# A change to a kernel

A Trainium2 kernel in Tile for eight cores. Each change is traced through the code before it is run; then its result is given, and at the end why.

## The inputs

From the reference program:

~~~python
D_MODEL = 1024
BATCH = 1
SEQ = 1024
DEPTH = 1
HEAD_DIM = 64
NA_HEADS = 8
NA_WIDTH = NA_HEADS * HEAD_DIM
NA_KH = 8
NA_KW = 16
GRID_W = 64
SWA_Q_HEADS = 8
SWA_KV_HEADS = 2
SWA_WIDTH = SWA_Q_HEADS * HEAD_DIM
SWA_KV_WIDTH = SWA_KV_HEADS * HEAD_DIM
SWA_WINDOW = 128
SWA_BLOCK = 128
ROPE_THETA = 10000.0
MIX_WIDTH = NA_WIDTH + SWA_WIDTH
LN_EPS = 1e-5
MASK_VALUE = -1e30
SECTION_WIDTHS = (NA_WIDTH, NA_WIDTH, NA_WIDTH, NA_WIDTH, SWA_WIDTH, SWA_KV_WIDTH, SWA_KV_WIDTH, SWA_WIDTH)
IN_WIDTH = sum(SECTION_WIDTHS)
SPLIT_POINTS = tuple(sum(SECTION_WIDTHS[:i + 1]) for i in range(len(SECTION_WIDTHS) - 1))
DEEPNORM_ALPHA = (2.0 * DEPTH) ** 0.25
DEEPNORM_BETA = (8.0 * DEPTH) ** -0.25
kernel_name = "hymba_natten_swa_deepnorm_encoder"
_drawn_inputs = setup_float32
def setup_float32(seed: int = 0) -> dict:
    key = jax.random.key(0)
    k_x, k_in, k_rpb, k_sink, k_out, k_g, k_b = jax.random.split(key, 7)
    x = jax.random.normal(k_x, (BATCH, SEQ, D_MODEL), jnp.float32)
    col_scale = jnp.concatenate([
        jnp.ones((2 * NA_WIDTH,), jnp.float32),
        jnp.full((NA_WIDTH,), DEEPNORM_BETA, jnp.float32),
        jnp.ones((NA_WIDTH + SWA_WIDTH + SWA_KV_WIDTH,), jnp.float32),
        jnp.full((SWA_KV_WIDTH,), DEEPNORM_BETA, jnp.float32),
        jnp.ones((SWA_WIDTH,), jnp.float32),
    ])
    w_in = jax.random.normal(k_in, (DEPTH, D_MODEL, IN_WIDTH), jnp.float32) * (D_MODEL ** -0.5) * col_scale
    rel_pos_bias = 0.02 * jax.random.normal(k_rpb, (DEPTH, NA_HEADS, 2 * NA_KH - 1, 2 * NA_KW - 1), jnp.float32)
    sink_logits = 0.5 * jax.random.normal(k_sink, (DEPTH, SWA_Q_HEADS), jnp.float32)
    w_out = jax.random.normal(k_out, (DEPTH, MIX_WIDTH, D_MODEL), jnp.float32) * (MIX_WIDTH ** -0.5) * DEEPNORM_BETA
    ln_gain = 1.0 + 0.02 * jax.random.normal(k_g, (DEPTH, D_MODEL), jnp.float32)
    ln_bias = 0.02 * jax.random.normal(k_b, (DEPTH, D_MODEL), jnp.float32)
    return {"x": x, "w_in": w_in, "rel_pos_bias": rel_pos_bias, "sink_logits": sink_logits,
            "w_out": w_out, "ln_gain": ln_gain, "ln_bias": ln_bias}
def setup_float32(seed=0):
    import zlib
    import numpy as np
    out = dict(_drawn_inputs(seed))
    spreads = {}
    factors = {'rel_pos_bias': 64.0, 'sink_logits': 64.0, 'ln_gain': 7.316, 'ln_bias': 7.415}
    for name, (base, spread) in spreads.items():
        noise = np.random.default_rng([zlib.crc32(name.encode()), seed]).standard_normal(out[name].shape)
        drawn = base * np.exp(spread * noise) if base else spread * noise
        out[name] = __import__('jax').numpy.asarray(drawn.astype(out[name].dtype))
    for name, factor in factors.items():
        out[name] = (out[name] * factor).astype(out[name].dtype)
    return out
def setup_inputs():
    return {k: jnp.asarray(v).astype(jnp.bfloat16) for k, v in setup_float32(0).items()}
~~~

## The kernel

This version passes the check below.

~~~python
import ml_dtypes
import numpy as np
from concourse import mybir, bass
from concourse.libnrt import ArmIdentity
from concourse.kernels.custom_comms.operand import get_peer_info
PA = {ArmIdentity(k, n=128).logical: ArmIdentity(k, n=128).pa for k in range(128)}
DT = mybir.dt.bfloat16
F32 = mybir.dt.float32
ACTF = mybir.ActivationFunctionType
OP = mybir.AluOpType
ALPHA = 2.0 ** 0.25
NEG = -1e30
KS = [0, 8, 24, 40]
KWID = [24, 32, 32, 24]
def input_shard_spec():
    return {
        "x": (None, ("core_a", "core_b", "hbm"), None),
        "rel_pos_bias": (None, ("core_a", "core_b", "hbm"), None, None),
        "sink_logits": (None, ("core_a", "core_b", "hbm")),
    }
def bf(a):
    return np.ascontiguousarray(np.asarray(a, np.float32)).astype(ml_dtypes.bfloat16)
def edge_masks():
    rm = np.full((128, 2, 12), NEG, np.float32)
    cms = []
    for p in range(128):
        for h in range(2):
            r0 = min(max(8 * h + p // 16 - 4, 0), 8)
            for kr in range(12):
                if r0 <= kr + 4 * h < r0 + 8:
                    rm[p, h, kr] = 0.0
    for b in (0, 1, 3):
        m = np.full((128, KWID[b]), NEG, np.float32)
        for p in range(128):
            c0 = min(max(16 * b + p % 16 - 8, 0), 48)
            for j in range(KWID[b]):
                if c0 <= KS[b] + j < c0 + 16:
                    m[p, j] = 0.0
        cms.append(m)
    return np.concatenate([rm.reshape(128, 24)] + cms, 1)
def swa_mask():
    q = np.arange(128)[:, None]
    j = np.arange(128)[None, :]
    prev = np.where(j >= q, 0.0, NEG)
    nxt = np.where(j <= q, 0.0, NEG)
    return np.concatenate([prev, np.zeros((128, 128)), nxt], 1)
def rope_tables():
    inv = 10000.0 ** (-np.arange(0, 64, 2) / 64.0)
    ang = inv[:, None] * np.arange(1024)[None, :]
    cos, sin = np.cos(ang), np.sin(ang)
    return np.concatenate([cos, cos], 0), np.concatenate([sin, sin], 0)
def rot_matrix():
    m = np.zeros((64, 64), np.float32)
    for d in range(32):
        m[d + 32, d] = -1.0
        m[d, d + 32] = 1.0
    return m
def consts():
    rot = rot_matrix()
    eye = np.eye(64, dtype=np.float32)
    cols = [np.concatenate([rot, rot], 0)]
    for mat in (eye, rot):
        for h in range(2):
            m = np.zeros((128, 128), np.float32)
            m[64 * h:64 * h + 64, 0:64] = mat
            m[64 * h:64 * h + 64, 64:128] = mat
            cols.append(m)
    cols.append(swa_mask())
    return np.concatenate(cols, 1)
def kernel(tc, ins, outs):
    nc = tc.nc
    x, w, wo = ins["x"], ins["w_in"], ins["w_out"]
    out = outs[0]
    cosv, sinv = rope_tables()
    cpack = consts()
    NCP = cpack.shape[1]
    c_em = nc.inline_tensor(bf(edge_masks()), name="c_em")
    c_pack = nc.inline_tensor(bf(cpack), name="c_pack")
    c_qtab = nc.inline_tensor(bf(np.concatenate([sinv, cosv], 0)), name="c_qtab")
    kt = np.zeros((128, 8, 256), np.float32)
    for r in range(8):
        kt[:, r, 0:128] = np.tile(cosv[:, r * 128:(r + 1) * 128], (2, 1))
        kt[:, r, 128:256] = np.tile(sinv[:, r * 128:(r + 1) * 128], (2, 1))
    c_ktab = nc.inline_tensor(bf(kt.reshape(128, 2048)), name="c_ktab")
    c_zero = nc.inline_tensor(bf(np.zeros((1, 264))), name="c_zero")
    kk, mm = np.arange(128)[:, None], np.arange(128)[None, :]
    comb = np.concatenate([(kk % 64 == mm % 64) / 1024.0, (kk % 32 == mm % 32) / 1024.0, np.full((128, 128), 1e-5 / 128)], 1)
    c_comb = nc.inline_tensor(comb.astype(np.float32), name="c_comb")
    scr = nc.dram_tensor("rpb_scr", [1, 768], DT)
    with tc.sbuf_pool(name="sb", bufs=1) as sb, tc.sbuf_pool(name="wk", bufs=4) as wk, \
            tc.psum_pool(name="pa", bufs=4) as pa_, tc.psum_pool(name="pb", bufs=2) as pb_, \
            tc.psum_pool(name="pc", bufs=2) as pc_, tc.manual_schedule():
        S = lambda shape, name, d=DT: sb.tile(shape, d, name=name)
        xn = [S([128, 512], f"xn{i}") for i in range(2)]
        em = S([128, 104], "em")
        cp = S([128, NCP], "cp")
        wt = [S([128, 8, 128], f"w{i}") for i in range(3)]
        wkv = S([128, 8, 256], "wkv")
        qtab = S([128, 1024], "qtab")
        ktab = S([128, 256], "ktab")
        combT = S([128, 384], "combT", F32)
        sink = S([128, 1], "sink")
        nsink = S([128, 1], "nsink", F32)
        rpbT = S([128, 512], "rpbT")
        wos = S([128, 8, 1024], "wos")
        PH = [(0, 2), (2, 1), (3, 1)]
        TK = [32 * n for _, n in PH]
        FC = [256 * n for _, n in PH]
        xres = [S([128, FC[i]], f"xres{i}") for i in range(3)]
        gbt = [S([128, 2, 512], "gb0"), S([128, 2, 256], "gb1")]
        mine = [S([128, 256], f"mine{p}") for p in range(4)]
        xTp = [S([128, 8, 256], f"xT{p}") for p in range(4)]
        kvs = S([128, 8, 192], "kvs")
        kvr = S([128, 8, 256], "kvr")
        mix = [S([128, 8, TK[i]], f"mix{i}") for i in range(3)]
        rcv = [S([128, 8, TK[i]], f"rcv{i}") for i in range(3)]
        zo = [S([128, FC[i]], f"zo{i}") for i in range(3)]
        gat = [S([128, 8, FC[i]], f"gat{i}") for i in range(3)]
        warm = S([128, 512], "warm")
        qT = S([128, 1024], "qT")
        qP = S([128, 1024], "qP")
        qS = S([128, 1024], "qS")
        kT = S([128, 1024], "kT")
        th = S([128, 1024], "th")
        G = S([128, 1024], "G")
        vE = S([128, 8, 128], "vE")
        vM = S([128, 8, 128], "vM")
        nsw = [S([128, 392], f"nsw{i}", F32) for i in range(4)]
        nc.sync.dma_start(out=xn[0][:], in_=x[0, :, 0:512])
        nc.sync.dma_start(out=xn[1][:], in_=x[0, :, 512:1024])
        pid = nc.sync.partition_id()
        pida = nc.scalar.partition_id()
        ident = S([128, 128], "ident")
        ones = S([128, 128], "ones")
        nc.gpsimd.memset(ones[:], 1.0)
        nc.gpsimd.affine_select(ident[:], ones[:], [[-1, 128]], OP.is_equal, 0.0, base=0, channel_multiplier=1)
        def wload(eng, pd, i, hf):
            c = [(0, 2048), (512, 1024), (1536, 2816)][i][hf]
            eng.dma_start(out=wt[i][:, :, hf * 64:(hf + 1) * 64],
                          in_=w[0, :, bass.ds(pd * 64 + c, 64)].rearrange("(k p) c -> p k c", p=128))
        for i in range(2):
            for hf in range(2):
                wload(nc.scalar, pida, i, hf)
        z_ap = scr[0:1, 0:1]
        nc.sync.dma_start(out=bass.AP(z_ap.tensor, z_ap.offset, [[597, 2], [1, 132]]),
                          in_=c_zero[0:1, 0:264].rearrange("o (a b) -> (o a) b", a=2))
        r_ap = ins["rel_pos_bias"][0, 0, 14:15, 0:1]
        with nc.allow_non_contiguous_dma(reason="small reversed table"):
            nc.sync.dma_start(out=scr[0, 132:597].rearrange("(a b) -> b a", b=31),
                              in_=bass.AP(r_ap.tensor, r_ap.offset, [[1, 31], [-31, 15]]))
        nc.sync.dma_start(out=em[:], in_=c_em[:])
        nc.sync.dma_start(out=sink[:], in_=ins["sink_logits"][0:1, 0:1].partition_broadcast(128))
        nc.sync.dma_start(out=wkv[:], in_=w[0, :, 2560:2816].rearrange("(k p) c -> p k c", p=128))
        s_ap = scr[0:1, 15:16]
        nc.sync.dma_start(out=rpbT[:, 0:497],
                          in_=bass.AP(s_ap.tensor, s_ap.offset, [[31, 8], [-1, 16], [1, 497]]))
        nc.sync.dma_start(out=ktab[:], in_=c_ktab[:, bass.ds(pid * 256, 256)])
        nc.sync.dma_start(out=cp[:], in_=c_pack[:])
        for hf in range(2):
            wload(nc.sync, pid, 2, hf)
        nc.sync.dma_start(out=qtab[:], in_=c_qtab[:])
        rotm = cp[64:128, 0:64]
        dup = [cp[:, 64 + 128 * i:192 + 128 * i] for i in range(4)]
        swm = cp[:, 576:960]
        RM = [em[:, 12 * h:12 + 12 * h] for h in range(2)]
        CM = {0: em[:, 24:48], 1: em[:, 48:80], 3: em[:, 80:104]}
        with tc.collective(replica_groups=[list(range(8))],
                           shared_outs=[t[:] for t in xTp] + [kvr[:, :, 64:256]] + [t[:] for t in rcv + gat], sems=11) as cc:
            sems = cc.sems
            nc.vector.memset(warm[:], 0.0)
            mhalf = S([128, 1], "mhalf", F32)
            def warmup(n):
                wps = pa_.tile([128, 512], F32, name="s")
                for _ in range(n):
                    nc.tensor.matmul(wps[:], warm[:, 0:128], warm[:], start=True, stop=True)
            warmup(4)
            for p2 in range(2):
                tp = pb_.tile([128, 1024], DT, name="tp")
                for k in range(4):
                    nc.tensor.transpose(tp[:, k * 128:(k + 1) * 128], xn[p2][:, k * 128:(k + 1) * 128], ident[:])
                for q in range(2):
                    nc.vector.tensor_copy(mine[2 * p2 + q][:], tp[:, q * 256:(q + 1) * 256])
            for p in range(4):
                inc = cc.remote_dma_broadcast_einops(xTp[p][:], mine[p][:], remote_sem=sems[p], repeat="R p f -> S p R f")
                if p == 0:
                    nc.gpsimd.memset(vE[:], 0.0)
                    nc.gpsimd.memset(vM[:], 0.0)
            nc.gpsimd.memset(qP[64:128, :], 0.0)
            nc.gpsimd.memset(mhalf[:], -0.5)
            nc.gpsimd.memset(kvr[:, :, 0:64], 0.0)
            for p in range(4):
                cc.wait_inc(sems[p], inc, acquire=[xTp[p][:]])
            warmup(8)
            def xTk(k, h):
                return xTp[k // 2][:, 4 * h:4 * h + 4, (k % 2) * 128:(k % 2) * 128 + 128]
            Bt = {}
            T1h = S([128, 2, 12, 32], "T1h")
            for h in range(2):
                st = (15 - (4 if h == 0 else 0)) * 31
                v = rpbT[:, st:st + 1]
                tv = bass.AP(v.tensor, v.offset, [v.ap[0], [-31, 12], [1, 32]])
                nc.vector.tensor_tensor(T1h[:, h], tv, RM[h].unsqueeze(2).broadcast_to([128, 12, 32]), OP.add)
            for h in range(2):
                for b in (0, 1, 3):
                    W = KWID[b]
                    j0 = 8 if b == 0 else 0
                    t = S([128, 12 * W], f"B{h}{b}")
                    nc.vector.tensor_tensor(t[:].rearrange("p (m j) -> p m j", j=W), T1h[:, h, :, j0:j0 + W],
                                            CM[b].unsqueeze(1).broadcast_to([128, 12, W]), OP.add)
                    Bt[(h, b)] = t
                Bt[(h, 2)] = Bt[(h, 1)]
            nc.vector.tensor_scalar(nsink[:], sink[:], -1.0, None, OP.mult)
            for i in range(4):
                nc.vector.tensor_copy(nsw[i][:, 384:385], nsink[:])
            kv_ = {}
            def kvproj():
                pkv = kv_["p"] = pb_.tile([128, 512], F32, name="tp")
                mk = lambda k: mine[k // 2][:, (k % 2) * 128:(k % 2) * 128 + 128]
                for k in range(8):
                    nc.tensor.matmul(pkv[:, 0:128], wkv[:, k, 0:128], mk(k), start=k == 0, stop=k == 7)
                for k in range(8):
                    nc.tensor.matmul(pkv[:, 128:256], mk(k), wkv[:, k, 128:256], start=k == 0, stop=k == 7)
                kb = kv_["kb"] = S([128, 128], "kb")
                nc.vector.tensor_copy(kb[:], pkv[:, 0:128])
                nc.scalar.copy(kvs[:, :, 0:64].rearrange("p (h g) c -> p h g c", g=4),
                               pkv[:, 128:256].rearrange("p (h c) -> p h c", h=2).unsqueeze(2).broadcast_to([128, 2, 4, 64]))
            def kvrope():
                kb = kv_["kb"]
                pr = pb_.tile([128, 512], F32, name="tp")
                for i in range(4):
                    nc.tensor.matmul(pr[:, i * 128:(i + 1) * 128], dup[i], kb[:], start=True, stop=True)
                k1 = S([128, 512], "k1")
                nc.vector.tensor_tensor(k1[:].rearrange("p (t h c) -> p t h c", t=2, h=2), pr[:].rearrange("p (t h c) -> p t h c", t=2, h=2),
                                        ktab[:].rearrange("p (t c) -> p t c", t=2).unsqueeze(2).broadcast_to([128, 2, 2, 128]), OP.mult)
                for h in range(2):
                    nc.vector.tensor_tensor(kvs[:, 4 * h:4 * h + 4, 64:192],
                                            k1[:, h * 128:(h + 1) * 128].unsqueeze(1).broadcast_to([128, 4, 128]),
                                            k1[:, 256 + h * 128:256 + (h + 1) * 128].unsqueeze(1).broadcast_to([128, 4, 128]), OP.add)
                inc = cc.remote_dma_broadcast_einops(kvr[:, :, 64:256], kvs[:], remote_sem=sems[10], rearrange="R p s f -> s p R f")
                cc.wait_inc(sems[10], inc, acquire=[kvr[:, :, 64:256]])
                loads()
            ps = [pa_.tile([128, 512], F32, name="s") for _ in range(3)] + [pc_.tile([128, 512], F32, name="o")]
            for p in range(4):
                for t in range(2):
                    for k in (2 * p, 2 * p + 1):
                        for h in range(2):
                            nc.tensor.matmul(ps[2 * t + h][:], wt[t][:, k, :], xTk(k, h), start=k == 0, stop=k == 7)
            H = [slice(0, 512), slice(512, 1024)]
            def qperm(hh):
                nc.vector.tensor_copy(qP[0:64, :].rearrange("p (b h r c) -> p h r b c", b=4, h=2, r=8)[:, hh],
                                      qT[0:64, H[hh]].rearrange("p (r b c) -> p r b c", b=4, r=8))
            def loads():
                nc.vector.tensor_copy(wos[0:1, 0, 0:1], kvs[0:1, 7, 64:65])
                for hf in range(2):
                    nc.sync.dma_start(out=wos[hf * 64:(hf + 1) * 64, :, :],
                                      in_=wo[0, hf * 512:(hf + 1) * 512, :].rearrange("(r p) f -> p r f", p=64))
                with nc.allow_non_contiguous_dma(reason="row groups"):
                    for i, (b0, nb) in enumerate(PH):
                        ng = 4 // nb
                        for cg in range(ng):
                            for rr in range(2):
                                p0 = cg * TK[i] + rr * 16 * nb
                                nc.sync.dma_start(out=xres[i][p0:p0 + 16 * nb, :],
                                                  in_=x[0, rr * 64 + 16 * b0:rr * 64 + 16 * b0 + 16 * nb, cg * FC[i]:(cg + 1) * FC[i]])
                    for t, ng in ((0, 2), (1, 4)):
                        f = 1024 // ng
                        for j, nm in enumerate(("ln_gain", "ln_bias")):
                            for cg in range(ng):
                                nc.sync.dma_start(out=gbt[t][cg * (128 // ng):(cg + 1) * (128 // ng), j, :],
                                                  in_=ins[nm][0:1, cg * f:(cg + 1) * f].partition_broadcast(128 // ng))
                nc.sync.dma_start(out=combT[:], in_=c_comb[:])
            vch = {}
            def vstrip(s):
                t = sb.tile([128, 16 * KWID[s]], DT, name=f"vS{s}")
                nc.gpsimd.tensor_copy(t[64:128, :].rearrange("p (r c) -> p r c", c=KWID[s]),
                                      kT[64:128, :].rearrange("p (r c) -> p r c", c=64)[:, :, KS[s]:KS[s] + KWID[s]])
                return t
            nc.scalar.activation(qT[:, H[0]], ps[0][:], ACTF.Copy, scale=0.125)
            nc.scalar.activation(qT[:, H[1]], ps[1][:], ACTF.Copy, scale=0.125)
            qperm(0)
            qperm(1)
            nc.vector.tensor_copy(kT[:, H[0]], ps[2][:])
            nc.scalar.copy(kT[:, H[1]], ps[3][:])
            kvproj()
            vst = {s: vstrip(s) for s in (0, 3, 1, 2)}
            def vtrans(pair):
                tp = pb_.tile([128, 1024], DT, name="tp")
                rows = 4 * KWID[pair[0]]
                dst = vE if rows == 96 else vM
                for si, s in enumerate(pair):
                    for rc in range(4):
                        o = si * 4 + rc
                        nc.tensor.transpose(tp[0:rows, o * 64:o * 64 + 64], vst[s][64:128, rc * rows:(rc + 1) * rows],
                                            ident[64:128, 64:128])
                        vch[(s, rc)] = dst[0:rows, o, :]
                nc.vector.tensor_copy(dst[0:rows, :, 0:64], tp[0:rows, 0:512].rearrange("p (o c) -> p o c", c=64))
            zp = {}
            def zproj(h, ks):
                def f():
                    if h not in zp:
                        zp[h] = pa_.tile([128, 512], F32, name="s")
                    pz = zp[h]
                    for k in ks:
                        nc.tensor.matmul(pz[:], wt[2][:, k, :], xTk(k, h), start=k == 0, stop=k == 7)
                return f
            def ztanh(h):
                nc.scalar.activation(th[:, H[h]], zp[h][:], ACTF.Tanh, scale=0.5)
            def zgate(h):
                nc.vector.scalar_tensor_tensor(G[:, H[h]], th[:, H[h]], 1.0, zp[h][:], OP.add, OP.mult)
            def qrope(h):
                rp = pa_.tile([128, 512], F32, name="s")
                nc.tensor.matmul(rp[0:64, :], rotm, qT[64:128, H[h]], start=True, stop=True)
                nc.vector.tensor_tensor(qS[0:64, H[h]], rp[0:64, :], qtab[0:64, H[h]], OP.mult)
            def qcos(h):
                nc.vector.tensor_tensor(qS[64:128, H[h]], qT[64:128, H[h]], qtab[64:128, H[h]], OP.mult)
            kg = kT[:].rearrange("p (r c) -> p r c", c=64)
            blocks = [("n", b, hh) for b in (0, 1, 2) for hh in range(2)] + [("w", n) for n in range(8)] \
                + [("n", 3, hh) for hh in range(2)]
            po = {}
            st_ = {}
            def get_po():
                if not po:
                    for hh in range(2):
                        po[hh] = pc_.tile([128, 512], F32, name="o")
                        nc.tensor.matmul(po[hh][:], warm[:, 0:128], warm[:], start=True, stop=False, skip_group_check=True)
                return po
            def do_S(i):
                bl = blocks[i]
                d = st_[i] = {}
                sp = pa_.tile([128, 512], F32, name="s")
                d["s"] = sp
                if bl[0] == "n":
                    _, b, hh = bl
                    n = 12 * KWID[b]
                    nc.tensor.matmul(sp[:, 0:n], qP[:, b * 256 + hh * 128:b * 256 + hh * 128 + 128],
                                     kg[:, 4 * hh:4 * hh + 12, KS[b]:KS[b] + KWID[b]], start=True, stop=True)
                    d["n"], d["bias"], d["chunks"] = n, Bt[(hh, b)][:], [(b, hh + c) for c in range(3)]
                    d["cw"] = 4 * KWID[b]
                else:
                    nb = bl[1]
                    lo, hi = max(nb - 1, 0), min(nb + 2, 8)
                    n = (hi - lo) * 128
                    nc.tensor.matmul(sp[:, 0:n], qS[:, nb * 128:(nb + 1) * 128], kvr[:, lo:hi, 128:256], start=True, stop=True)
                    m0 = 128 if nb == 0 else 0
                    d["n"], d["bias"], d["chunks"] = n, swm[:, m0:m0 + n], [("w", c) for c in range(lo, hi)]
                    d["cw"] = 128
            def do_ttr(i):
                d = st_[i]
                n = d["n"]
                mx = d["mx"] = wk.tile([128, 4], F32, name="mx")
                if blocks[i][0] == "w":
                    ns = nsw[i % 4]
                    lo, hi = 384 - n, 385
                    nc.vector.tensor_tensor_reduce(ns[:, lo:384], d["s"][:, 0:n], d["bias"], -1.0, nsink[:, 0:1], OP.add, OP.min, mx[:, 0:1])
                else:
                    ns = wk.tile([128, 384], F32, name="nsn")
                    lo, hi = 0, n
                    nc.vector.tensor_tensor_reduce(ns[:, 0:n], d["s"][:, 0:n], d["bias"], -1.0, 1e38, OP.add, OP.min, mx[:, 0:1])
                P = d["P"] = wk.tile([128, 400], DT, name="P")
                nc.scalar.activation(P[:, 0:hi - lo], ns[:, lo:hi], ACTF.Exp, bias=mx[:, 0:1], scale=-1.0, accum_out=mx[:, 1:2])
            def do_norm(i):
                d = st_[i]
                mx, P, n = d["mx"], d["P"], d["n"]
                nc.vector.reciprocal(mx[:, 2:3], mx[:, 1:2])
                nc.gpsimd.tensor_scalar(P[:, 0:n], P[:, 0:n], mx[:, 2:3], 0.5, OP.mult, OP.mult)
            def do_T(i):
                d = st_[i]
                P, cw, nch = d["P"], d["cw"], len(d["chunks"])
                pt = pb_.tile([128, 1024], DT, name="tp")
                for c in range(nch):
                    nc.tensor.transpose(pt[0:cw, c * 128:(c + 1) * 128], P[:, c * cw:(c + 1) * cw], ident[:])
                PT = d["PT"] = wk.tile([128, 384], DT, name="PT")
                eng = nc.vector.tensor_copy if i % 3 == 0 else nc.scalar.copy
                eng(PT[0:cw, 0:nch * 128], pt[0:cw, 0:nch * 128])
            first = {}
            def do_PV(i):
                d = st_[i]
                bl = blocks[i]
                cw, nch, PT = d["cw"], len(d["chunks"]), d["PT"]
                pos = get_po()
                if bl[0] == "n":
                    _, b, hh = bl
                    o = pos[hh][:].rearrange("p (r c) -> p r c", c=64)[:, :, 16 * b:16 * b + 16]
                    st0 = b < 2
                    lh = [vch[c] for c in d["chunks"]]
                else:
                    nb = bl[1]
                    pg = pos[nb // 4][:].rearrange("p (r c) -> p r c", c=64)
                    lh = [kvr[:, c[1], 0:128] for c in d["chunks"]]
                    r2 = 2 * (nb % 4)
                    for half in range(2):
                        o = pg[:, r2:r2 + 2, 32 * half:32 * half + 32]
                        for c in range(nch):
                            nc.tensor.matmul(o, lh[c], PT[0:cw, c * 128:(c + 1) * 128].rearrange("p (r c) -> p r c", c=64)[:, :, 32 * half:32 * half + 32],
                                             start=False, stop=False, skip_group_check=True)
                    return
                for c in range(nch):
                    nc.tensor.matmul(o, lh[c], PT[0:cw, c * 128:(c + 1) * 128], start=False, stop=False,
                                     skip_group_check=True)
            Gg = G[:].rearrange("p (r c) -> p r c", c=64)
            def gate(i):
                b0, nb = PH[i]
                for hh in range(2):
                    cs = slice(16 * b0, 16 * (b0 + nb))
                    pog = po[hh][:].rearrange("p (r c) -> p r c", c=64)
                    nc.vector.tensor_tensor(mix[i][:].rearrange("p s (rr c) -> p (s rr) c", rr=2)[:, 8 * hh:8 * hh + 8, :],
                                            pog[:, :, cs], Gg[:, 8 * hh:8 * hh + 8, cs], OP.mult)
                inc = cc.remote_dma_broadcast_einops(rcv[i][:], mix[i][:], remote_sem=sems[4 + i], rearrange="R p s f -> s p R f")
                cc.wait_inc(sems[4 + i], inc, acquire=[rcv[i][:]])
            pys = {}
            def op(i):
                py = pys[i] = pa_.tile([128, 512], F32, name="s")
                tk, fc = TK[i], FC[i]
                for R in range(8):
                    for cg in range(1024 // fc):
                        nc.tensor.matmul(py[cg * tk:(cg + 1) * tk, 0:fc], rcv[i][:, R, :], wos[:, R, cg * fc:(cg + 1) * fc],
                                         start=R == 0, stop=R == 7, skip_group_check=True, tile_position=(0, cg * tk))
            onec = S([128, 1], "onec", F32)
            nc.gpsimd.memset(onec[:], 1.0)
            def lnorm(i):
                py, fc = pys[i], FC[i]
                cm = combT[:, 0:128] if fc == 512 else combT[:, 128:256]
                gb = gbt[0] if fc == 512 else gbt[1]
                r = S([128, fc], f"r{i}", F32)
                sq = S([128, fc], f"sq{i}", F32)
                st = S([128, 8], f"st{i}", F32)
                nc.vector.scalar_tensor_tensor(r[:], xres[i][:], ALPHA, py[:, 0:fc], OP.mult, OP.add, accum_out=st[:, 0:1])
                nc.scalar.activation(sq[:], r[:], ACTF.Square, accum_out=st[:, 1:2])
                pst = pa_.tile([128, 512], F32, name="s")
                nc.tensor.matmul(pst[:, 0:2], cm, st[:, 0:2], start=True, stop=False, skip_group_check=True)
                nc.tensor.matmul(pst[:, 1:2], combT[:, 256:384], onec[:], start=False, stop=True, skip_group_check=True)
                nc.vector.tensor_copy(st[:, 2:4], pst[:, 0:2])
                nc.vector.scalar_tensor_tensor(st[:, 5:6], st[:, 2:3], st[:, 2:3], st[:, 3:4], OP.mult, OP.subtract, reverse1=True)
                nc.gpsimd.tensor_tensor(st[:, 6:7], st[:, 5:6], mhalf[:], OP.pow)
                nc.vector.scalar_tensor_tensor(r[:], r[:], st[:, 2:3], gb[:, 0, :], OP.subtract, OP.mult)
                nc.vector.scalar_tensor_tensor(zo[i][:], r[:], st[:, 6:7], gb[:, 1, :], OP.mult, OP.add)
            def gather(i):
                for arm in tc.SwitchCoreId([mybir.EngineType.Pool], n=128):
                    me = arm.logical % 8
                    base = arm.logical - me
                    pa = PA[base]
                    peer = get_peer_info(arm.pa, pa)
                    cc.remote_dma(gat[i][:, me, :], zo[i][:], remote_sem=sems[7 + i], pid=pa.pnc, routing_id=pa.rid,
                                  dma_engine_mask=peer.peer_dma_mask)
                    if me == 0:
                        cc.wait_inc(sems[7 + i], sum(bin(get_peer_info(PA[base + k], pa).peer_dma_mask).count("1") for k in range(8)),
                                    acquire=[gat[i][:]])
            def steps(lo, hi, extra):
                for t in range(lo, hi):
                    if t + 1 < len(blocks) and t + 1 not in st_:
                        do_S(t + 1)
                    if t < len(blocks):
                        do_ttr(t)
                    if 0 <= t - 1 < len(blocks):
                        do_norm(t - 1)
                    for f in extra.get((t, "a"), ()):
                        f()
                    if 0 <= t - 2 < len(blocks):
                        do_T(t - 2)
                    if 0 <= t - 3 < len(blocks):
                        do_PV(t - 3)
                    for f in extra.get((t, "b"), ()):
                        f()
            do_S(0)
            do_S(1)
            zproj(0, range(8))()
            steps(0, 19, {
                (0, "a"): [kvrope],
                (1, "a"): [lambda: vtrans((0, 3)), lambda: ztanh(0)],
                (2, "a"): [lambda: zgate(0), lambda: vtrans((1, 2)), lambda: qcos(0)],
                (3, "a"): [lambda: qrope(0)],
                (4, "a"): [lambda: qcos(1), zproj(1, range(0, 4))],
                (5, "a"): [lambda: qrope(1), zproj(1, range(4, 8))],
                (6, "a"): [lambda: ztanh(1)],
                (7, "a"): [lambda: zgate(1)],
                (16, "b"): [lambda: gate(0), lambda: gate(1)],
                (18, "b"): [lambda: gate(2)],
            })
            op(0)
            lnorm(0)
            gather(0)
            op(1)
            lnorm(1)
            op(2)
            gather(1)
            lnorm(2)
            gather(2)
        with tc.If(pid == 0):
            for i, (b0, nb) in enumerate(PH):
                tk, fc = TK[i], FC[i]
                for cg in range(1024 // fc):
                    for rr in range(2):
                        p0 = cg * tk + rr * 16 * nb
                        nc.sync.dma_start(
                            out=out[0].rearrange("(r rr c) f -> rr c r f", rr=2, c=64)[rr, 16 * b0:16 * (b0 + nb), :, cg * fc:(cg + 1) * fc],
                            in_=gat[i][p0:p0 + 16 * nb, :, :])
~~~

## The check

Each version is built for the chip and then run in the instruction-level simulator with its race detector on. The run must end, and the outputs must be finite and agree with the reference within bounds. A version can fail by a data race, a semaphore race, a deadlock, NaN or inf, wrong values, a read of memory that it has not written, or a refusal by the build. The simulator fills memory that was never written with NaN and refuses most reads of bytes that still belong to an earlier tile. Tile gives a tile its slot at its first write; tiles of one tag take their slots in the order in which the code first writes them, while other ready work may be reordered; a deadlock over slots is found when the kernel is built.

## Change 1, to the kernel above

~~~diff
--- before.py
+++ after.py
@@ -138,9 +138,10 @@
             c = [(0, 2048), (512, 1024), (1536, 2816)][i][hf]
             eng.dma_start(out=wt[i][:, :, hf * 64:(hf + 1) * 64],
                           in_=w[0, :, bass.ds(pd * 64 + c, 64)].rearrange("(k p) c -> p k c", p=128))
-        for i in range(2):
-            for hf in range(2):
-                wload(nc.scalar, pida, i, hf)
+        wload(nc.scalar, pida, 0, 0)
+        wload(nc.scalar, pida, 0, 1)
+        wload(nc.sync, pid, 1, 1)
+        wload(nc.scalar, pida, 1, 0)
         z_ap = scr[0:1, 0:1]
         nc.sync.dma_start(out=bass.AP(z_ap.tensor, z_ap.offset, [[597, 2], [1, 132]]),
                           in_=c_zero[0:1, 0:264].rearrange("o (a b) -> (o a) b", a=2))
@@ -182,9 +183,8 @@
                     nc.vector.tensor_copy(mine[2 * p2 + q][:], tp[:, q * 256:(q + 1) * 256])
             for p in range(4):
                 inc = cc.remote_dma_broadcast_einops(xTp[p][:], mine[p][:], remote_sem=sems[p], repeat="R p f -> S p R f")
-                if p == 0:
-                    nc.gpsimd.memset(vE[:], 0.0)
-                    nc.gpsimd.memset(vM[:], 0.0)
+            nc.gpsimd.memset(vE[:], 0.0)
+            nc.gpsimd.memset(vM[:], 0.0)
             nc.gpsimd.memset(qP[64:128, :], 0.0)
             nc.gpsimd.memset(mhalf[:], -0.5)
             nc.gpsimd.memset(kvr[:, :, 0:64], 0.0)
@@ -224,11 +224,13 @@
                 nc.vector.tensor_copy(kb[:], pkv[:, 0:128])
                 nc.scalar.copy(kvs[:, :, 0:64].rearrange("p (h g) c -> p h g c", g=4),
                                pkv[:, 128:256].rearrange("p (h c) -> p h c", h=2).unsqueeze(2).broadcast_to([128, 2, 4, 64]))
-            def kvrope():
+            def kvdup():
                 kb = kv_["kb"]
-                pr = pb_.tile([128, 512], F32, name="tp")
+                pr = kv_["pr"] = pb_.tile([128, 512], F32, name="tp")
                 for i in range(4):
                     nc.tensor.matmul(pr[:, i * 128:(i + 1) * 128], dup[i], kb[:], start=True, stop=True)
+            def kvrope():
+                pr = kv_["pr"]
                 k1 = S([128, 512], "k1")
                 nc.vector.tensor_tensor(k1[:].rearrange("p (t h c) -> p t h c", t=2, h=2), pr[:].rearrange("p (t h c) -> p t h c", t=2, h=2),
                                         ktab[:].rearrange("p (t c) -> p t c", t=2).unsqueeze(2).broadcast_to([128, 2, 2, 128]), OP.mult)
@@ -314,8 +316,8 @@
             def qcos(h):
                 nc.vector.tensor_tensor(qS[64:128, H[h]], qT[64:128, H[h]], qtab[64:128, H[h]], OP.mult)
             kg = kT[:].rearrange("p (r c) -> p r c", c=64)
-            blocks = [("n", b, hh) for b in (0, 1, 2) for hh in range(2)] + [("w", n) for n in range(8)] \
-                + [("n", 3, hh) for hh in range(2)]
+            blocks = [("n", b, hh) for b in (0, 1) for hh in range(2)] + [("w", n) for n in range(8)] \
+                + [("n", b, hh) for b in (2, 3) for hh in range(2)]
             po = {}
             st_ = {}
             def get_po():
@@ -370,7 +372,7 @@
                 for c in range(nch):
                     nc.tensor.transpose(pt[0:cw, c * 128:(c + 1) * 128], P[:, c * cw:(c + 1) * cw], ident[:])
                 PT = d["PT"] = wk.tile([128, 384], DT, name="PT")
-                eng = nc.vector.tensor_copy if i % 3 == 0 else nc.scalar.copy
+                eng = nc.vector.tensor_copy if i % 2 == 0 else nc.scalar.copy
                 eng(PT[0:cw, 0:nch * 128], pt[0:cw, 0:nch * 128])
             first = {}
             def do_PV(i):
@@ -417,15 +419,20 @@
                                          start=R == 0, stop=R == 7, skip_group_check=True, tile_position=(0, cg * tk))
             onec = S([128, 1], "onec", F32)
             nc.gpsimd.memset(onec[:], 1.0)
-            def lnorm(i):
+            lns = {}
+            def lnorm1(i):
                 py, fc = pys[i], FC[i]
-                cm = combT[:, 0:128] if fc == 512 else combT[:, 128:256]
-                gb = gbt[0] if fc == 512 else gbt[1]
                 r = S([128, fc], f"r{i}", F32)
                 sq = S([128, fc], f"sq{i}", F32)
                 st = S([128, 8], f"st{i}", F32)
+                lns[i] = (r, st)
                 nc.vector.scalar_tensor_tensor(r[:], xres[i][:], ALPHA, py[:, 0:fc], OP.mult, OP.add, accum_out=st[:, 0:1])
                 nc.scalar.activation(sq[:], r[:], ACTF.Square, accum_out=st[:, 1:2])
+            def lnorm2(i):
+                fc = FC[i]
+                r, st = lns[i]
+                cm = combT[:, 0:128] if fc == 512 else combT[:, 128:256]
+                gb = gbt[0] if fc == 512 else gbt[1]
                 pst = pa_.tile([128, 512], F32, name="s")
                 nc.tensor.matmul(pst[:, 0:2], cm, st[:, 0:2], start=True, stop=False, skip_group_check=True)
                 nc.tensor.matmul(pst[:, 1:2], combT[:, 256:384], onec[:], start=False, stop=True, skip_group_check=True)
@@ -463,6 +470,7 @@
                         f()
             do_S(0)
             do_S(1)
+            kvdup()
             zproj(0, range(8))()
             steps(0, 19, {
                 (0, "a"): [kvrope],
@@ -473,17 +481,20 @@
                 (5, "a"): [lambda: qrope(1), zproj(1, range(4, 8))],
                 (6, "a"): [lambda: ztanh(1)],
                 (7, "a"): [lambda: zgate(1)],
-                (16, "b"): [lambda: gate(0), lambda: gate(1)],
+                (14, "b"): [lambda: gate(0)],
+                (16, "b"): [lambda: gate(1), lambda: op(0)],
+                (17, "b"): [lambda: lnorm1(0)],
                 (18, "b"): [lambda: gate(2)],
             })
-            op(0)
-            lnorm(0)
+            op(1)
+            lnorm2(0)
             gather(0)
-            op(1)
-            lnorm(1)
+            lnorm1(1)
+            lnorm2(1)
+            gather(1)
             op(2)
-            gather(1)
-            lnorm(2)
+            lnorm1(2)
+            lnorm2(2)
             gather(2)
         with tc.If(pid == 0):
             for i, (b0, nb) in enumerate(PH):
~~~

### Trace

1. The diff, hunk by hunk.
   - Weight loads: the load of `wt[1][:, :, 64:128]` moves from the scalar queue to the sync queue; same bytes.
   - `vE`/`vM` memsets move out of the `if p == 0`, after all four broadcasts.
   - `kvrope` is split: `kvdup` holds the four matmuls into `pr` (tag "tp"), `kvrope` the rest.
   - `blocks`: the two b=2 blocks move from positions 4 and 5 to after the eight "w" blocks.
   - `do_T`: the copy engine is chosen by `i % 2` in place of `i % 3`.
   - `lnorm` is split into `lnorm1` and `lnorm2`, joined by `lns`.
   - `kvdup()` is called between `do_S(1)` and `zproj(0, ...)`.
   - Extras and tail: `gate(0)` at step 14, `gate(1)` and `op(0)` at 16, `lnorm1(0)` at 17; the tail is reordered.

2. Weight load. `wload(nc.sync, pid, 1, 1)` uses the sync engine's own `pid`, defined above it. The four calls still cover (0,0), (0,1), (1,0), (1,1), so `wt[0]` and `wt[1]` are whole. The Trainium skill (DMA page) has completion read from semaphores rather than from the queue, and Tile generates those from the tile accesses. This closes.

3. Memsets. `vE` and `vM` are next touched by `vtrans` at step 1, which overwrites columns 0:64. The memsets still precede that in the code, so the write-after-write edge points the same way. Closed.

4. `kvdup`. It reads `kv_["kb"]`, set in `kvproj()`, and `dup[i]`, slices of `cp`. `kvproj()` is called before `do_S(0)`, so the name exists. The "tp" order is still pkv, `pr`, vtrans (0,3), vtrans (1,2), then `pt`. With two slots, pkv is freed by the `kb` and `kvs` copies; `pr` is freed by the `k1` multiply at step 0, before vtrans (1,2) needs a slot. Closed.

5. New block numbering: 0=(n,0,0), 1=(n,0,1), 2=(n,1,0), 3=(n,1,1), 4..11 = w0..w7, 12=(n,2,0), 13=(n,2,1), 14=(n,3,0), 15=(n,3,1). In the passing code w0 was block 6. Question: are the operands of w0 ready two steps earlier?
   - The w branch reads `qS[:, nb * 128:(nb + 1) * 128]`, all 128 partitions, and `kvr[:, lo:hi, 128:256]`.
   - `kvr` columns 64:256 come from the broadcast and its wait in `kvrope` at (0,"a"). Ready.
   - `qS[64:128, 0:512]` is written by `qcos(0)` at (2,"a").
   - `qS[0:64, 0:512]` is written only by `qrope(0)`: `nc.vector.tensor_tensor(qS[0:64, H[h]], rp[0:64, :], ...)`, at (3,"a").

6. Steps by hand.
   - t=0: `do_S(1)` is skipped, as block 1 is already in `st_`; ttr(0); then `kvrope`.
   - t=1: `do_S(2)`, ttr(1), norm(0), vtrans (0,3), ztanh(0).
   - t=2: `do_S(3)`, ttr(2), norm(1), zgate(0), vtrans (1,2), qcos(0), T(0).
   - t=3: the first statement is `do_S(t + 1)` = `do_S(4)`, now w0. Only after it, ttr(3) and norm(2) does the loop `for f in extra.get((t, "a"), ())` call `qrope(0)`.
   
   So the matmul of w0 is traced before the only write of `qS[0:64, 0:128]`. In the old order t=3 gave `do_S(4)` = (n,2,0), which reads `qP` and `kg`; w0 came at t=5, after `qrope(0)`.

7. Could another line fill those bytes? `qS = S([128, 1024], "qS")` is a tile of its own in a pool with bufs=1. A search for `qS` gives `qrope`, `qcos` and the read in `do_S`; no memset touches it (the memset is on `qP[64:128, :]`). The extras for steps 1 to 4 lie between the last two hunks and are unchanged, so `qrope(0)` stays at step 3. Could Tile put `qrope(0)` ahead of the read? Its dependencies follow the traced order, so a later write of read bytes must wait for that read. The hole stands on every schedule.

8. What comes out. The slot of `qS` was taken by the first write, `qcos(0)`, so the tile exists and is half written. Partitions 0:64 of columns 0:128 hold the simulator's NaN fill. The w0 matmul contracts over all 128 partitions with `n = 256`, so every score in `sp[:, 0:256]` becomes NaN. Adding the finite mask leaves NaN in `ns`; `Exp` carries it into `P` and `accum_out`, then into `po`, `mix` and the output.

9. Other w blocks. w1 is `do_S(5)` at t=4, after `qrope(0)` in step 3: filled. w4 is block 8, `do_S(8)` at t=7; `qcos(1)` is at step 4 and `qrope(1)` at step 5: filled. Only w0 is short.

10. Gates. PV(11) runs at t=14 before the "b" extras, so all of b=0, b=1 and the w blocks are in `po` when `gate(0)` reads columns 0:32. PV(13) runs at t=16 before `gate(1)` reads 32:48; PV(15) at t=18 before `gate(2)`. Later PV matmuls write the banks that `gate(0)` reads; the Trainium skill (PSUM page) calls for guarding by bank and quadrant, and Tile serializes a same-bank pair of two engines within a tensor. Closed.

11. `op(0)` at step 16 waits for `rcv[0]` from all cores. Each core's `gate(0)` needs only PV(11) and earlier work, so no cycle forms. `wos` is loaded from `loads()` at step 0. The "s" tag has four slots; the last score tile, S(15), is read at step 15, and py0, py1, pst0 and py2 follow in order with readers traced after them. No slot deadlock shows.

12. `lnorm1`/`lnorm2`: `lns[i]` is set before each `lnorm2(i)`; `r` and `st` keep their names and sizes. `gather(i)` follows `lnorm2(i)` each time, on separate semaphores 7+i. The `i % 2` copy runs on VectorE or ScalarE, both able to read PSUM. These close.

13. Weighing. One fault, certain on every schedule: w0's score matmul consumes `qS[0:64, 0:128]` before `qrope(0)` writes it. Its root is a never-written read (G). The tile is partly written and no earlier tile owns the bytes, so nothing printed refuses the read; the fill is NaN, and NaN is what should surface first, in the w0 scores. The forecast is a failure by NaN, with G as the near alternative.

Verdict before the run: it produces NaN or inf (chance of passing: 3 in 100).

### Result

The version read memory that it had not written, or went out of bounds.

~~~text
concourse.bass_interp.WorkerFailure: Worker process crashed during simulation: 2 (exit code 1), 3 (exit code 1), 6 (exit code 1), 7 (exit code 1), 8 (exit code 1)
Worker 2 raised RuntimeError: Attempt to read data for sbuf tensor qS_156 (id: 51) accessed memory that's partially uninitialized
(The other workers' errors are in this exception's `raised`, and on stderr.)
~~~

## Trying a fix

Steps 6 and 7 already found this: `qS_156` is the tile `qS`, and "partially uninitialized" is its part `qS[0:64, 0:128]` under `do_S(4)`. With the new block order kept, a repair must trace `qrope(0)` before step 3's score matmul; step 2 does so.

~~~diff
--- before.py
+++ after.py
@@ -476,6 +476,5 @@
                 (0, "a"): [kvrope],
                 (1, "a"): [lambda: vtrans((0, 3)), lambda: ztanh(0)],
-                (2, "a"): [lambda: zgate(0), lambda: vtrans((1, 2)), lambda: qcos(0)],
-                (3, "a"): [lambda: qrope(0)],
+                (2, "a"): [lambda: zgate(0), lambda: vtrans((1, 2)), lambda: qcos(0), lambda: qrope(0)],
                 (4, "a"): [lambda: qcos(1), zproj(1, range(0, 4))],
                 (5, "a"): [lambda: qrope(1), zproj(1, range(4, 8))],
~~~

Both halves of `qS[:, 0:512]` are now written in step 2, before `do_S(4)` in step 3. The new order gives `rp` an "s" slot before S(4). Live there are at most `zp[0]`, S(2), S(3) and `rp`, four tiles for four slots, and `zgate(0)` and `ttr(2)` are traced earlier. The first fault may still hide one in the reordered gates or tail, but their order reads sound, so a pass is likely. Chance of passing: 88 in 100.

The patched version passed the check.

The run confirms that tracing `qrope(0)` at (2, "a") clears the refusal with the new block order kept, and that no second fault stops the check. It does not show behaviour on a chip, where the patched version was not run. The patch cures the fault and gives up only the later place of `qrope(0)`, behind S(4); no part of the change is undone. (2, "b") would also precede `do_S(4)`, though no run tested it.

## Why change 1 failed

The rule comes from the check: a matmul's read of bytes that were never written is refused at the read, even where other bytes of the tile are written. In `steps`, `do_S(t + 1)` comes first in a trip, so the extras of trip t are too late for it.

In the passing kernel the `qrope(0)` line is the same, but w0 is scored at t=5, two trips after it.

A chip would be harmed too (not run): the code orders the read before the write, so the matmul would contract leftover bytes in 64 of its 128 rows into w0's scores.

The trace in hindsight. The forecast named the right cause but the wrong first symptom: it expected NaN, and the simulator refused the read instead. Step 6 decided the cause, with steps 5 and 7.

Step 13 is false: "nothing printed refuses the read". The printed check fails "a read of memory that it has not written", and the run shows that this covers a partly written tile. Step 8's chain from `sp` to the output was therefore never reached. Step 8 also says that the tile "is half written": `qcos(0)` fills a quarter of `qS`, and the slice that w0 reads is half written.

Step 3 is false in part: "`vE` and `vM` are next touched by `vtrans` at step 1". After its memset `vM` is next touched by `vtrans((1, 2))` at step 2.

Step 11 miscounts: "py0, py1, pst0 and py2 follow in order". The order is py0, py1, pst0, pst1, py2, pst2.

No second fault was named, and the patched version's pass shows none.

To carry over. When blocks are reordered in a software pipeline, recompute the trip at which each block's early stage (here `do_S(t + 1)`) reads its operands, and compare it with the trip of every producer kept at a fixed step, for each partition half separately. Where the bytes that a matmul reads were never written, expect the simulator's refusal at the read before any NaN further on.
